# A change to a kernel

A Trainium2 kernel in Tile. Each change is traced through the code before it is run; then its result is given, and at the end why.

## The inputs

From the reference program:

~~~python
D_MODEL = 1024
BATCH = 1
SEQ = 1024
DEPTH = 1
MEM_LEN = 256
DIFF_HEADS = 8
DIFF_HEAD_DIM = 64
DIFF_WIDTH = DIFF_HEADS * 2 * DIFF_HEAD_DIM
Q_BLOCK = 128
RET_HEADS = 4
RET_KEY_DIM = 128
RET_VAL_DIM = 256
RET_QK_WIDTH = RET_HEADS * RET_KEY_DIM
RET_WIDTH = RET_HEADS * RET_VAL_DIM
RET_CHUNK = 128
LRU_WIDTH = D_MODEL
LRU_BLOCKS = 8
LRU_BLOCK_W = LRU_WIDTH // LRU_BLOCKS
CONV_WIDTH = 4
LRU_C = 8.0
N_BRANCH = 3
XA_HEADS = 4
XA_HEAD_DIM = 128
XA_WIDTH = XA_HEADS * XA_HEAD_DIM
D_FF = 4 * D_MODEL
IN_WIDTHS = (DIFF_WIDTH, DIFF_WIDTH, DIFF_WIDTH, RET_QK_WIDTH, RET_QK_WIDTH, RET_WIDTH, RET_WIDTH, LRU_WIDTH, LRU_WIDTH, N_BRANCH * D_MODEL)
IN_COLS = 3 * DIFF_WIDTH + 2 * RET_QK_WIDTH + 2 * RET_WIDTH + 2 * LRU_WIDTH + N_BRANCH * D_MODEL
kernel_name = 'hybrid_diffattn_retention_rglru_gated'
~~~

The reference program's inputs, by name, type and shape:

~~~text
x: float32 [1, 1024, 1024]
mem: float32 [1, 256, 1024]
norm_mix: float32 [1, 1024]
w_in: float32 [1, 1024, 11264]
diff_lq1: float32 [1, 64]
diff_lk1: float32 [1, 64]
diff_lq2: float32 [1, 64]
diff_lk2: float32 [1, 64]
diff_subln: float32 [1, 128]
lru_conv_w: float32 [1, 4, 1, 1024]
lru_conv_b: float32 [1, 1024]
lru_wa: float32 [1, 8, 128, 128]
lru_ba: float32 [1, 1024]
lru_wx: float32 [1, 8, 128, 128]
lru_bx: float32 [1, 1024]
lru_lambda: float32 [1, 1024]
w_branch: float32 [1, 3, 1024, 1024]
w_out: float32 [1, 1024, 1024]
norm_xattn: float32 [1, 1024]
norm_mem: float32 [1, 1024]
xa_wq: float32 [1, 1024, 512]
xa_wkv: float32 [1, 1024, 1024]
xa_wo: float32 [1, 512, 1024]
norm_mlp: float32 [1, 1024]
mlp_w1: float32 [1, 1024, 4096]
mlp_w2: float32 [1, 4096, 1024]
norm_final: float32 [1024]
~~~

## The kernel

This version passes the check below. Parts that the changes do not touch are left out, as marked.

~~~python
import math
from contextlib import ExitStack
import numpy as np
import concourse.bass as bass
import concourse.tile as tile
from concourse import mybir
F32 = mybir.dt.float32
F32R = mybir.dt.float32r
AF = mybir.ActivationFunctionType
ALU = mybir.AluOpType
AX = mybir.AxisListType
PSUM = bass.MemoryType.PSUM
DRAM = bass.MemoryType.DRAM
P = 128
S = 1024
D = 1024
KT = 8
HB = 512
MEM = 256
# ... lines 20 to 26 left out
NV = V_LAM + 8
def f32(ap):
    return ap.bitcast(F32)
class Split:
    def __init__(self, hi, lo):
        self.hi, self.lo = hi, lo
    def __getitem__(self, key):
        return Split(self.hi[key], self.lo[key])
# ... lines 35 to 41 stand in the diff
        nc.tensor.matmul(ps, lhsT=lhs.hi, rhs=rhs.lo, start=False, stop=False)
        nc.tensor.matmul(ps, lhsT=lhs.lo, rhs=rhs.hi, start=False, stop=stop)
    def mmk(self, ps, pairs):
        n = len(pairs)
        for i, (l, r) in enumerate(pairs):
            self.mm3(ps, l, r, i == 0, i == n - 1)
    def split(self, dst, src, lo_engine=None):
        ins = self.nc.scalar.copy(dst.hi, src)
        (lo_engine or self.nc.vector).tensor_tensor(dst.lo, src, f32(dst.hi), op=ALU.subtract)
        return ins
    def after(self, key, ins):
        prev = self.last.get(key)
        if prev is not None:
            self.tc.add_manual_dep(
# ... lines 56 to 88 stand in the diff
        return g
    def setup(self):
        nc, tc, a, ctx = self.nc, self.tc, self.a, self.ctx
        self.const = ctx.enter_context(tc.tile_pool(name="const", bufs=1))
        self.small = ctx.enter_context(tc.tile_pool(name="small", bufs=4))
        self.stage = ctx.enter_context(tc.tile_pool(name="stage", bufs=3))
        self.wpool = ctx.enter_context(tc.tile_pool(name="wpool", bufs=4))
        self.dram = ctx.enter_context(tc.tile_pool(name="dram", bufs=1, space=DRAM))
        self.ps = ctx.enter_context(tc.tile_pool(name="ps", bufs=2, space=PSUM))
# ... lines 98 to 103 stand in the diff
        self.ident, self.ones, self.tril, self.negm = (cm[:, i, :] for i in range(4))
        self.mhalf = self.const.tile([P, 8], F32, name="mhalf")
        nc.gpsimd.memset(self.mhalf, -0.5)
        self.vec = self.const.tile([P, NV], F32, name="vec")
        self.eps5 = self.const.tile([P, 1], F32, name="eps5")
# ... lines 109 to 117 stand in the diff
        nc.vector.tensor_reduce(l2, pr, axis=AX.X, op=ALU.add)
        nc.scalar.activation(l2, l2, AF.Exp)
        lam = sm.tile([1, 1], F32, name="lam")
        nc.vector.tensor_tensor(lam, l2[:, 0:1], l2[:, 1:2], op=ALU.subtract)
        nc.vector.tensor_scalar(lam, lam, -1.0, -(0.8 - 0.6), op0=ALU.mult, op1=ALU.add)
        lp = self.ps.tile([P, HB], F32, tag="mm", name="lp")
        nc.tensor.matmul(lp[:, 0:1], lhsT=self.ones[0:1, :], rhs=lam, start=True, stop=True)
        self.nlam = sm.tile([P, 1], F32, name="nlam")
        nc.vector.tensor_copy(self.nlam, lp[:, 0:1])
        self.sub8 = sm.tile([P, 1], F32, name="sub8")
        nc.vector.tensor_scalar(self.sub8, self.vec[:, V_SUB:V_SUB + 1], 1.0 - (0.8 - 0.6), None, op0=ALU.mult)
        lam8 = self.vec[:, V_LAM:V_LAM + 8]
        t = [sm.tile([P, 8], F32, name=f"sp{i}") for i in range(4)]
        nl, z, u, sr = t
        nc.vector.tensor_scalar(nl, lam8, -1.0, None, op0=ALU.mult)
        nc.vector.tensor_tensor(z, lam8, nl, op=ALU.max)
        nc.scalar.activation(z, z, AF.Exp, scale=-1.0)
        nc.vector.tensor_scalar(u, z, 2.0, None, op0=ALU.add)
        nc.vector.reciprocal(u, u)
        nc.vector.tensor_tensor(z, z, u, op=ALU.mult)
        nc.vector.tensor_tensor(u, z, z, op=ALU.mult)
        nterm = 9
        nc.vector.tensor_scalar(sr, u, 1.0 / (2 * nterm + 1), 1.0 / (2 * nterm - 1), op0=ALU.mult, op1=ALU.add)
        for k in range(nterm - 2, -1, -1):
            nc.vector.tensor_tensor(sr, sr, u, op=ALU.mult)
            nc.vector.tensor_scalar(sr, sr, 1.0 / (2 * k + 1), None, op0=ALU.add)
        nc.vector.tensor_tensor(sr, sr, z, op=ALU.mult)
        nc.vector.tensor_scalar(sr, sr, 2.0, None, op0=ALU.mult)
        nc.vector.tensor_scalar(nl, nl, 0.0, None, op0=ALU.max)
        nc.vector.tensor_tensor(sr, sr, nl, op=ALU.add)
        self.sp4 = sm.tile([P, 8], F32, name="sp4")
        self.spm8 = sm.tile([P, 8], F32, name="spm8")
        nc.vector.tensor_scalar(self.sp4, sr, 4.0, None, op0=ALU.mult)
# ... lines 151 to 172 stand in the diff
        ps = self.ps.tile([P, 2, 256], F32, tag="mm", name="psg")
        for j in range(2):
            self.mmk(ps[:, j, :], [(self.hs(2 * pr + j, kt), self.wg[kt // 4][:, kt % 4, :]) for kt in range(KT)])
        self.nc.scalar.activation(self.sg[h][:, 2 * pr:2 * pr + 2, :], ps, AF.Silu)
    def ret_proj(self, h, n, c):
# ... lines 178 to 180 left out
        ps = self.ps.tile([P, HB], F32, tag="mm", name="psq")
# ... lines 182 to 184 left out
        for j in range(2):
            w = self.rdec[:, n, h, j:j + 1]
            src = ps[:, j * P:(j + 1) * P]
# ... lines 188 to 194 left out
        ks = rp.tile([P, 2, P], F32R, tag="ks", name="ks", bufs=3)
# ... lines 196 to 198 left out
    def ret_trans(self, h, n, c):
        tp = self.rps.tile([P, 2, P], F32, tag="tp", name="tpr", bufs=2)
# ... lines 201 to 217 left out
            kv = self.rps.tile([P, 256], F32, tag="kv", name="kv")
# ... lines 219 to 228 left out
    def ret_out(self, h, n, c):
# ... lines 230 to 236 left out
        rs = self.small.tile([P, 1], F32, tag="rsr", name="rsr")
# ... lines 238 to 240 left out
        nc.vector.tensor_scalar(on, on, rs, None, op0=ALU.mult)
# ... lines 242 to 244 left out
        tpo = self.rps.tile([P, 2, P], F32, tag="tp", name="tpo", bufs=2)
# ... lines 246 to 253 left out
    def retention(self):
        self.ret_consts()
        stages = [self.ret_proj, self.ret_trans, self.ret_state, self.ret_out, self.ret_store]
        cs = [(h, n, {}) for h in range(4) for n in range(8)]
        for t in range(len(cs) + len(stages) - 1):
            if t < len(cs) and cs[t][1] == 0:
                for pr in range(4):
                    self.ret_gate(cs[t][0], pr)
            for k, f in enumerate(stages):
                if 0 <= t - k < len(cs):
# ... lines 264 to 269 stand in the diff
        self.sin = rp.tile([P, 8, P], F32, name="sin")
        self.rdec = rp.tile([P, 8, 4, 2], F32, name="rdec")
        nc.scalar.dma_start(self.rdec, a["rdec"])
# ... lines 273 to 279 stand in the diff
        vs = [Split(v[:, 0], v[:, 1]) for v in vs]
        self.vd[2 * pr], self.vd[2 * pr + 1] = vs
        for sp in range(4):
            ps = self.ps.tile([P, 2, 2, P], F32, tag="mm", name="psv")
            for j in range(2):
                self.mmk(ps[:, j].rearrange("p a b -> p (a b)"),
                         [(self.hs(2 * sp + j, kt), wv[kt // 4][:, kt % 4, :]) for kt in range(KT)])
# ... lines 287 to 294 left out
        for half in range(2):
            ps = self.ps.tile([P, HB], F32, tag="mm", name="psk")
# ... lines 297 to 302 left out
        for half in range(2):
            ps = self.ps.tile([P, HB], F32, tag="mm", name="psk")
# ... lines 305 to 317 left out
            sc = aps.tile([P, 2 * HB], F32, tag="sc", name="sc", bufs=2)
# ... lines 319 to 322 left out
            mx = self.small.tile([P, 1], F32, tag="mx", name="mx")
# ... lines 324 to 349 left out
            self.oTd = self.aps.tile([P, HB], F32, tag="oT", name="oT")
# ... lines 351 to 362 left out
        oT = self.oTd
# ... lines 364 to 367 left out
        nc.scalar.activation(sq, ms, AF.Ln, bias=self.eps5, scale=1.0 / P)
        nc.scalar.activation(sq, sq, AF.Exp, scale=-0.5)
        od = ap.tile([P, HB], F32, tag="od", name="od", bufs=2)
        nc.vector.scalar_tensor_tensor(od, oT, self.sub8, sq, op0=ALU.mult, op1=ALU.mult)
# ... lines 372 to 374 left out
        for _ in self.diff_v(0):
            pass
        for _ in self.diff_qk(0):
# ... lines 378 to 406 left out
        st = lp.tile([P, KT, P], F32, tag="lst", name="lst", bufs=1)
# ... lines 408 to 412 left out
    def lru(self, n, lp, lps):
        nc, a, vec = self.nc, self.a, self.vec
        col = lambda base, t=0: vec[:, base + 8 * t + n:base + 8 * t + n + 1]
        w = self.weight(a["w_lru"][n, 0], 8)
        lx = lp.tile([P, S + 3], F32, tag="lx", name="lx")
        nc.gpsimd.memset(lx[:, 0:3], 0.0)
        for half in range(2):
            ps = self.ps.tile([P, HB], F32, tag="mm", name="psl")
# ... lines 421 to 426 left out
        xs = lp.tile([P, 2, S], F32R, tag="xcs", name="xcs")
        xs = Split(xs[:, 0, :], xs[:, 1, :])
# ... lines 429 to 431 left out
        for half in range(2):
            ps = self.ps.tile([P, HB], F32, tag="mm", name="psl")
# ... lines 434 to 437 left out
        for dst, lw, vb in ((r, self.lwa, V_BA), (g, self.lwx, V_BX)):
            for half in range(2):
                sl = slice(half * HB, (half + 1) * HB)
# ... lines 441 to 444 left out
        nc.scalar.activation(t, r, AF.Tanh, scale=self.sp4[:, n:n + 1])
        nc.scalar.activation(r, r, AF.Exp, scale=self.spm8[:, n:n + 1])
# ... lines 447 to 453 left out
    def gates(self, count, pool, tag):
        nc = self.nc
        for _ in range(count):
            i = self.gate_order[self.n_gates]
            self.n_gates += 1
            w = self.weight(self.a["w_gate"][i], 8)
            for half in range(2):
                ps = self.ps.tile([P, HB], F32, tag="mm", name="psg")
                self.proj_T(w, half, ps)
                s = pool.tile([P, HB], F32, tag=tag, name="gs", bufs=2)
# ... lines 464 to 474 stand in the diff
                self.after("wdma", self.nc.sync.dma_start(st, src[kt * P:(kt + 1) * P, :]))
                self.after("wsplit", self.split(oT[kt], st, self.nc.gpsimd if kt % 2 else self.nc.vector))
                yield
        return oT, load()
    def branch(self, order, i, oT, bw, bps, nxt, first=0, mT=None):
        nc, a = self.nc, self.a
        for n in range(8):
            rows = slice(n * P, (n + 1) * P)
            grow = slice((i * 8 + n) * P, (i * 8 + n + 1) * P)
            wb = self.weight(a["w_br"][i * 8 + n], 8)
            for half in range(2):
                sl = slice(half * HB, (half + 1) * HB)
# ... lines 487 to 489 left out
                if order > 0:
                    pv = bw.tile([P, HB], F32, tag="pv", name="pv", bufs=3)
                    nc.sync.dma_start(pv, (self.acc0, self.acc1)[order - 1][rows, sl])
                ps = bps.tile([P, HB], F32, tag="b", name="psb", bufs=3)
                self.mmk(ps, [(wb[:, kt, :], oT[kt][:, sl]) for kt in range(KT)])
                y = bw.tile([P, HB], F32, tag="y", name="y", bufs=3)
                nc.vector.tensor_tensor(y, ps, sg, op=ALU.mult)
                if order > 0:
                    nc.vector.tensor_tensor(y, y, pv, op=ALU.add)
# ... lines 499 to 542 stand in the diff
            self.mmk(ps[:, 0:MEM], [(w[:, kt, :], hm[:, kt, :]) for kt in range(KT)])
            self.split(self.xK[:, h, :], ps[:, 0:MEM])
        w = [self.weight(a["w_xv"][u], 2) for u in range(4)]
        for m in range(2):
            ps = self.ps.tile([P, HB], F32, tag="mm", name="psxv")
            self.mmk(ps, [(hm[:, kt, m * P:(m + 1) * P], w[kt // 2][:, kt % 2, :]) for kt in range(KT)])
            self.split(self.xV[:, m, :], ps)
# ... lines 550 to 685 stand in the diff
                for st, _ in enumerate(self.norm_x(work, nps)):
                    if st == 1:
# ... lines 688 to 729 stand in the diff
    c = np.ascontiguousarray
    def units(w, kts):
        k, n = w.shape
        return c(w.reshape(k // (P * kts), kts, P, n).transpose(0, 2, 1, 3)).reshape(k // (P * kts), P, kts * n)
    def cols(w, width, kts):
        k, n = w.shape
# ... lines 736 to 741 left out
    dq, dk, dv, rq, rk, rv, rg, lx, ly, gt = (w[:, o[i]:o[i + 1]] for i in range(10))
    eo = lambda t: t.reshape(D, 4, 64, 2).transpose(0, 1, 3, 2).reshape(D, 4, P)
    ret = np.concatenate([eo(rq), eo(rk), rv.reshape(D, 4, 256)], axis=2).reshape(D, 4 * 512)
    col = lambda v: v.reshape(-1, P).T
    vec = np.concatenate([col(diff_subln[0]), col(lru_conv_w[0]), col(lru_conv_b[0]), col(lru_ba[0]), col(lru_bx[0]),
# ... lines 747 to 750 left out
    cs, sn = np.cos(phase), np.sin(phase)
# ... lines 752 to 787 left out
~~~

## The check

Each version is built for the chip and then run in the instruction-level simulator with its race detector on. The run must end, and the outputs must be finite and agree with the reference within bounds. A version can fail by a data race, a semaphore race, a deadlock, NaN or inf, wrong values, a read of memory that it has not written, or a refusal by the build. The simulator fills memory that was never written with NaN and refuses most reads of bytes that still belong to an earlier tile. Tile gives a tile its slot at its first write; tiles of one tag take their slots in the order in which the code first writes them, while other ready work may be reordered; a deadlock over slots is found when the kernel is built. The race detector takes semaphore waits and drains, with what follows from them, as order. Queue order serves between TensorE's matmuls and transposes, except in the row-tile case below; on another engine it does not order a compute instruction's write after an earlier compute instruction's read, whatever the distance. It also counts as data races, when nothing orders them, two engines on one PSUM bank and 32-partition quadrant, reads included; two matmuls from different row tiles of one tiling mode into one bank and quadrant; and two Pool instructions in which different Q7 cores both read or both write the same 16 partitions, the cores being counted from each operand's start partition. A wait on an engine's compute instruction covers its earlier compute instructions. Most reads of SBUF or PSUM bytes last written under another tensor's name are refused, padding included.

## Change 1, to the kernel above

~~~diff
--- before.py
+++ after.py
@@ -35,7 +35,7 @@
 class Kernel:
     def __init__(self, tc, a, out, ctx):
         self.tc, self.nc, self.a, self.out, self.ctx = tc, tc.nc, a, out, ctx
-        self.last = {}
+        self.last, self.put_off = {}, []
     def mm3(self, ps, lhs, rhs, start, stop):
         nc = self.nc
         nc.tensor.matmul(ps, lhsT=lhs.hi, rhs=rhs.hi, start=start, stop=False)
@@ -56,33 +56,42 @@
                 ins.ins, prev.ins.name, mybir.DependencyInfo(mybir.DependencyClass.NoSync, mybir.DependencyReason.DATA),
                 reason="program order")
         self.last[key] = ins
-    def weight(self, unit, kts, pool=None, tag="w", wbufs=2, dst=None):
+    def weight(self, unit, kts, pool=None, tag="w", wbufs=2, dst=None, lo=None):
         st = self.stage.tile([P, D], F32, tag="st", name="st")
         self.after("wdma", self.nc.sync.dma_start(st, unit))
         w = dst
         if dst is None:
             w = (pool or self.wpool).tile([P, 2, D], F32R, tag=tag, name=tag, bufs=None if pool is None else wbufs)
         s = Split(w[:, 0, :], w[:, 1, :])
-        self.after("wsplit", self.split(s, st, self.nc.gpsimd))
+        self.after("wsplit", self.split(s, st, lo or self.nc.gpsimd))
         return Split(*[p.rearrange("p (k c) -> p k c", k=kts) for p in (s.hi, s.lo)])
     def rstd(self, dst, src, scale, eps):
         g = self.nc.gpsimd
         g.tensor_scalar(dst, src, scale, eps, op0=ALU.mult, op1=ALU.add)
         g.tensor_tensor(dst, dst, self.mhalf[:, : dst.shape[-1]], op=ALU.pow)
-    def norm_T(self, xt, gain, dst, work, psum, tag):
+    def norm_rows(self, xt, gain, work, bufs=2):
         nc = self.nc
-        xs = work.tile([P, D], F32, tag="xs", name="xs")
+        xs = work.tile([P, D], F32, tag="xs", name="xs", bufs=bufs)
         ss = self.small.tile([P, 1], F32, tag="ss", name="ss", bufs=4)
         nc.scalar.activation(xs, xt, AF.Square, accum_out=ss)
         rs = self.small.tile([P, 1], F32, tag="rs", name="rs", bufs=4)
         self.rstd(rs, ss, 1.0 / D, 1e-6)
         nc.vector.scalar_tensor_tensor(xs, xt, rs, gain, op0=ALU.mult, op1=ALU.mult)
+        return xs
+    def rows_T(self, xs, dst, psum):
         for q in range(2):
-            tp = psum.tile([P, 4, P], F32, tag=tag, name="tp", bufs=2)
+            tp = psum.tile([P, 4, P], F32, tag="tp", name="tp", bufs=2)
             for k in range(4):
                 kt = 4 * q + k
-                nc.tensor.transpose(tp[:, k, :], xs[:, kt * P:(kt + 1) * P], self.ident)
-            self.split(dst[:, 4 * q:4 * q + 4, :], tp)
+                self.nc.tensor.transpose(tp[:, k, :], xs[:, kt * P:(kt + 1) * P], self.ident)
+            self.split(dst[q], tp)
+    def later(self, f=None, depth=1):
+        if f is not None:
+            self.put_off.append(f)
+        while len(self.put_off) > (depth if f is not None else max(0, len(self.put_off) - 1)):
+            self.put_off.pop(0)()
+            if f is None:
+                break
     def gain(self, pool, row):
         g = pool.tile([P, D], F32, tag="gain", name="gain")
         self.nc.sync.dma_start(g, self.a["gains"][row:row + 1, :].partition_broadcast(P))
@@ -98,6 +107,7 @@
         dr = lambda n, shape: self.dram.tile(shape, F32, name=n)
         self.orT, self.odT, self.olT = dr("orT", [D, S]), dr("odT", [D, S]), dr("olT", [D, S])
         self.acc0, self.acc1, self.gsp = dr("acc0", [D, S]), dr("acc1", [D, S]), dr("gsp", [3 * D, S])
+        self.h1 = self.dram.tile([8, 7, P, 2, HB], F32, name="h1")
         self.x2, self.x3 = dr("x2", [S, D]), dr("x3", [S, D])
         cm = self.const.tile([P, 4, P], F32, name="cm")
         nc.scalar.dma_start(cm, a["cmat"])
@@ -109,9 +119,9 @@
         nc.gpsimd.memset(self.eps5, 1e-5)
     def scalars(self):
         nc, a, sm = self.nc, self.a, self.const
-        nc.scalar.dma_start(self.vec, a["vec"])
+        self.after("wdma", nc.sync.dma_start(self.vec, a["vec"]))
         lq = sm.tile([1, 4, 64], F32, name="lq")
-        nc.scalar.dma_start(lq, a["dlam"])
+        self.after("wdma", nc.sync.dma_start(lq, a["dlam"]))
         pr = sm.tile([1, 2, 64], F32, name="pr")
         nc.vector.tensor_tensor(pr, lq[:, 0::2, :], lq[:, 1::2, :], op=ALU.mult)
         l2 = sm.tile([1, 2], F32, name="l2")
@@ -151,22 +161,22 @@
         nc.vector.tensor_scalar(self.spm8, sr, -8.0, None, op0=ALU.mult)
     def norm_x(self, work, psum):
         nc = self.nc
-        g = self.gain(work, 0)
         self.hT = []
         for half in range(2):
-            t = self.slotA.tile([P, 2, KT, HB], F32R, tag="sA", name="hT")
-            self.hT.append(Split(t[:, 0], t[:, 1]))
+            self.hT.append([self.block(self.slotA) for _ in range(2)])
         for st in range(8):
             xt = work.tile([P, D], F32, tag="xt", name="xt", bufs=6)
-            nc.sync.dma_start(xt, self.a["x"][st * P:(st + 1) * P, :])
+            self.after("wdma", nc.sync.dma_start(xt, self.a["x"][st * P:(st + 1) * P, :]))
+            if st == 0:
+                g = self.gain(work, 0)
             c = (st % 4) * P
-            self.norm_T(xt, g, self.hT[st // 4][:, :, c:c + P], work, psum, "tp")
+            self.rows_T(self.norm_rows(xt, g, work, 3), [b[:, :, c:c + P] for b in self.hT[st // 4]], psum)
             yield
     def hs(self, st, kt):
         c = (st % 4) * P
-        return self.hT[st // 4][:, kt, c:c + P]
+        return self.hT[st // 4][kt // 4][:, kt % 4, c:c + P]
     def ret_gate_weights(self, h):
-        self.wg = [self.weight(self.a["w_rg"][h, u], 4) for u in range(2)]
+        self.wg = [self.weight(self.a["w_rg"][h, u], 4, lo=self.nc.vector if h == 0 else None) for u in range(2)]
     def ret_gate(self, h, pr):
         if pr == 0:
             self.sg[h] = self.rp.tile([P, 8, 256], F32, tag="sg", name="sg", bufs=2)
@@ -264,6 +274,8 @@
                     f(*cs[t - k])
             if t < len(cs) and cs[t][1] == 1 and cs[t][0] < 3:
                 self.ret_gate_weights(cs[t][0] + 1)
+            if t == 12:
+                self.scalars()
     def ret_consts(self):
         nc, rp, a = self.nc, self.rp, self.a
         self.cos = rp.tile([P, 8, P], F32, name="cos")
@@ -273,7 +285,7 @@
         nc.scalar.dma_start(self.cos, a["cos"])
         nc.scalar.dma_start(self.sin, a["sin"])
     def proj_T(self, w, half, ps):
-        self.mmk(ps, [(w[:, kt, :], self.hT[half][:, kt, :]) for kt in range(KT)])
+        self.mmk(ps, [(w[:, kt, :], self.hT[half][kt // 4][:, kt % 4, :]) for kt in range(KT)])
     def diff_v(self, pr):
         wv = [self.weight(self.a["w_dv"][pr, u], 4) for u in range(2)]
         vs = [self.ap.tile([P, 2, 8, P], F32R, tag="v", name="vd", bufs=3) for _ in range(2)]
@@ -464,11 +476,11 @@
                 nc.vector.tensor_copy(s, ps)
                 nc.sync.dma_start(self.gsp[i * P:(i + 1) * P, half * HB:(half + 1) * HB], s)
                 yield
-    def load_oT(self, src, slots, tag):
+    def load_oT(self, src, slots):
         oT = []
-        for q in range(2):
-            t = slots.tile([P, 4, 2, S], F32R, tag=tag, name="oTs")
-            oT += [Split(t[:, k, 0, :], t[:, k, 1, :]) for k in range(4)]
+        for q in range(4):
+            t = slots.tile([P, 2, 2, S], F32R, tag="s", name="oTs")
+            oT += [Split(t[:, k, 0, :], t[:, k, 1, :]) for k in range(2)]
         def load():
             for kt in range(KT):
                 st = self.stage.tile([P, D], F32, tag="st", name="sto")
@@ -499,44 +511,45 @@
                 if order < 2:
                     nc.sync.dma_start((self.acc0, self.acc1)[order][rows, sl], y)
                 else:
-                    self.split(mT[half][:, n, :], y)
+                    self.split(mT[half][n // 4][:, n % 4, :], y)
             if n >= first and nxt is not None:
                 for _ in range(2):
                     next(nxt, None)
     def w_out(self, half, mT, w, hx, work, psum, g):
         nc, a = self.nc, self.a
-        xts = []
-        for cb in range(2):
-            for j in range(4):
-                st = 4 * half + j
-                if cb == 0:
-                    xt = work.tile([P, D], F32, tag="xt", name="xt2", bufs=4)
-                    nc.sync.dma_start(xt, a["x"][st * P:(st + 1) * P, :])
-                    xts.append(xt)
+        for j in range(4):
+            rows = slice((4 * half + j) * P, (4 * half + j + 1) * P)
+            xt = work.tile([P, D], F32, tag="xt", name="xt2", bufs=2)
+            nc.sync.dma_start(xt, a["x"][rows, :])
+            for cb in range(2):
                 ps = self.ps.tile([P, HB], F32, tag="mm", name="pso")
-                self.mmk(ps, [(mT[half][:, kt, j * P:(j + 1) * P], w[cb][kt // 2][:, kt % 2, :]) for kt in range(KT)])
+                self.mmk(ps, [(mT[half][kt // 4][:, kt % 4, j * P:(j + 1) * P], w[cb][kt // 2][:, kt % 2, :]) for kt in range(KT)])
                 sl = slice(cb * HB, (cb + 1) * HB)
-                nc.vector.tensor_tensor(xts[j][:, sl], xts[j][:, sl], ps, op=ALU.add)
-                if cb == 1:
-                    nc.sync.dma_start(self.x2[st * P:(st + 1) * P, :], xts[j])
-                    self.norm_T(xts[j], g, hx[:, :, j * P:(j + 1) * P], work, psum, "tp")
-    def slot(self, pool, tag):
-        return pool.tile([P, 2, KT, HB], F32R, tag=tag, name="slot")
-    def mem_path(self, work, psum):
-        nc, a = self.nc, self.a
-        kv = self.slotB.tile([P, 4, 2, D], F32R, tag="sB", name="kvox")
+                nc.vector.tensor_tensor(xt[:, sl], xt[:, sl], ps, op=ALU.add)
+            nc.sync.dma_start(self.x2[rows, :], xt)
+            xs = self.norm_rows(xt, g, work)
+            self.later(lambda xs=xs, j=j: self.rows_T(xs, [b[:, :, j * P:(j + 1) * P] for b in hx], psum))
+    def block(self, pool):
+        t = pool.tile([P, 2, 4, HB], F32R, tag="s", name="block")
+        return Split(t[:, 0], t[:, 1])
+    def mem_slot(self):
+        kv, hm = (self.slotB.tile([P, 2, 2, D], F32R, tag="s", name="kvox") for _ in range(2))
         K, V = kv[:, 0].rearrange("p t (h m) -> p t h m", m=MEM), kv[:, 1].rearrange("p t (m e) -> p t m e", e=HB)
         self.xK, self.xV = Split(K[:, 0], K[:, 1]), Split(V[:, 0], V[:, 1])
-        self.ox = [Split(kv[:, 2 + t // 2, t % 2].rearrange("p (c e) -> p c e", e=HB), None) for t in range(4)]
-        hi, lo = kv[:, 2], kv[:, 3]
-        hm = Split(hi.rearrange("p a (k m) -> p (a k) m", m=MEM), lo.rearrange("p a (k m) -> p (a k) m", m=MEM))
-        ov = Split(hi.rearrange("p a (k m) -> p (a k) m", m=HB), lo.rearrange("p a (k m) -> p (a k) m", m=HB))
-        self.ox = ov
+        view = lambda t, m: t.rearrange("p a (k m) -> p (a k) m", m=m)
+        self.hm, ox = (Split(view(hm[:, 0], m), view(hm[:, 1], m)) for m in (MEM, HB))
+        self.ox = [ox]
+    def mem_norm(self, work):
         g = self.gain(work, 2)
+        self.mxs = []
         for m in range(2):
-            xt = work.tile([P, D], F32, tag="xt", name="xtm", bufs=4)
-            nc.sync.dma_start(xt, a["mem"][m * P:(m + 1) * P, :])
-            self.norm_T(xt, g, hm[:, :, m * P:(m + 1) * P], work, psum, "tp")
+            xt = work.tile([P, D], F32, tag="xt", name="xtm", bufs=2)
+            self.nc.sync.dma_start(xt, self.a["mem"][m * P:(m + 1) * P, :])
+            self.mxs.append(self.norm_rows(xt, g, work))
+    def mem_path(self, psum):
+        nc, a, hm = self.nc, self.a, self.hm
+        for m in range(2):
+            self.rows_T(self.mxs[m], [hm[:, 4 * q:4 * q + 4, m * P:(m + 1) * P] for q in range(2)], psum)
         for h in range(4):
             w = self.weight(a["w_xk"][h], 8)
             ps = self.ps.tile([P, HB], F32, tag="mm", name="psxk")
@@ -550,136 +563,326 @@
     def xa_q(self, half, h, c):
         w = self.weight(self.a["w_xq"][h], 8)
         ps = self.ps.tile([P, HB], F32, tag="mm", name="psxq")
-        self.mmk(ps, [(w[:, kt, :], self.hx[half][:, kt, :]) for kt in range(KT)])
-        u = (4 * half + h) % 3
+        self.mmk(ps, [(w[:, kt, :], self.hx[half][kt // 4][:, kt % 4, :]) for kt in range(KT)])
+        u = h
         c["q"] = Split(self.xt_q[:, u, 0, :], self.xt_q[:, u, 1, :])
         self.split(c["q"], ps)
-    def xa_scores(self, half, h, c):
+    def xa_scores(self, half, h, c, sp):
         nc = self.nc
         scale = 128.0 ** -0.5
-        c["p"] = []
-        for sp in range(2):
-            sc = self.xps.tile([P, 2, MEM], F32, tag="sc", name="scx", bufs=2)
-            for j in range(2):
-                s = (2 * sp + j) * P
-                self.mm3(sc[:, j, :], c["q"][:, s:s + P], self.xK[:, h, :], True, True)
-            mx = self.small.tile([P, 2], F32, tag="mxx", name="mxx")
-            nc.vector.tensor_reduce(mx, sc, axis=AX.X, op=ALU.max, negate=True)
-            nc.vector.tensor_scalar(mx, mx, scale, None, op0=ALU.mult)
-            p = self.xw.tile([P, 2, MEM], F32, tag="px", name="px", bufs=3)
-            l = self.small.tile([P, 2], F32, tag="lx", name="lxs")
-            for j in range(2):
-                nc.scalar.activation(p[:, j, :], sc[:, j, :], AF.Exp, bias=mx[:, j:j + 1], scale=scale, accum_out=l[:, j:j + 1])
-            nc.vector.reciprocal(l, l)
-            for j in range(2):
-                nc.vector.tensor_scalar(p[:, j, :], p[:, j, :], l[:, j:j + 1], None, op0=ALU.mult)
-            c["p"].append(p)
-    def xa_trans(self, half, h, c):
+        sc = self.xps.tile([P, 2, MEM], F32, tag="sc", name="scx", bufs=2)
+        for j in range(2):
+            s = (2 * sp + j) * P
+            self.mm3(sc[:, j, :], c["q"][:, s:s + P], self.xK[:, h, :], True, True)
+        mx = self.small.tile([P, 2], F32, tag="mxx", name="mxx")
+        nc.vector.tensor_reduce(mx, sc, axis=AX.X, op=ALU.max, negate=True)
+        nc.vector.tensor_scalar(mx, mx, scale, None, op0=ALU.mult)
+        if sp == 0:
+            c["p"] = self.xw.tile([P, 4, MEM], F32, tag="ts", name="px", bufs=2)
+        p = c["p"][:, 2 * sp:2 * sp + 2, :]
+        l = self.small.tile([P, 2], F32, tag="lx", name="lxs")
+        for j in range(2):
+            nc.scalar.activation(p[:, j, :], sc[:, j, :], AF.Exp, bias=mx[:, j:j + 1], scale=scale, accum_out=l[:, j:j + 1])
+        nc.vector.reciprocal(l, l)
+        for j in range(2):
+            nc.vector.tensor_scalar(p[:, j, :], p[:, j, :], l[:, j:j + 1], None, op0=ALU.mult)
+    def xa_trans(self, half, h, c, sp):
         u = h % 2
         c["pT"] = Split(self.xt_p[:, u, 0], self.xt_p[:, u, 1])
-        for sp in range(2):
-            tp = self.xps.tile([P, 2, 2, P], F32, tag="tp", name="tpx")
-            for m in range(2):
-                for j in range(2):
-                    self.nc.tensor.transpose(tp[:, m, j, :], c["p"][sp][:, j, m * P:(m + 1) * P], self.ident)
-            self.split(c["pT"][:, :, sp * 256:(sp + 1) * 256], tp.rearrange("p m j c -> p m (j c)"))
+        tp = self.xps.tile([P, 2, 2, P], F32, tag="tp", name="tpx")
+        for m in range(2):
+            for j in range(2):
+                self.nc.tensor.transpose(tp[:, m, j, :], c["p"][:, 2 * sp + j, m * P:(m + 1) * P], self.ident)
+        self.split(c["pT"][:, :, sp * 256:(sp + 1) * 256], tp.rearrange("p m j c -> p m (j c)"))
     def xa_av(self, half, h, c):
         av = self.xps.tile([P, HB], F32, tag="av", name="av", bufs=1)
         self.mmk(av, [(self.xV[:, m, h * P:(h + 1) * P], c["pT"][:, m, :]) for m in range(2)])
-        self.split(self.ox[:, h, :], av)
-    def xa_out(self, half, hf, work, g):
-        nc, a = self.nc, self.a
-        w = [[self.weight(a["w_xo"][cb, u], 2) for u in range(2)] for cb in range(2)]
-        for j in range(4):
-            st = 4 * half + j
-            xt = work.tile([P, D], F32, tag="xt", name="xt3", bufs=4)
-            nc.sync.dma_start(xt, self.x2[st * P:(st + 1) * P, :])
-            for cb in range(2):
-                ps = self.ps.tile([P, HB], F32, tag="mm", name="psxo")
-                self.mmk(ps, [(self.ox[:, kt, j * P:(j + 1) * P], w[cb][kt // 2][:, kt % 2, :]) for kt in range(4)])
-                sl = slice(cb * HB, (cb + 1) * HB)
-                nc.vector.tensor_tensor(xt[:, sl], xt[:, sl], ps, op=ALU.add)
+        self.split(self.ox[half][:, h, :], av)
+    def xa_out(self, st, cb, g):
+        nc, half, j = self.nc, st // 4, st % 4
+        if cb == 0:
+            self.xts[st] = self.xw.tile([P, D], F32, tag="xt", name="xt3", bufs=2)
+            nc.sync.dma_start(self.xts[st], self.x2[st * P:(st + 1) * P, :])
+        xt = self.xts[st]
+        ps = self.ps.tile([P, HB], F32, tag="mm", name="psxo")
+        self.mmk(ps, [(self.ox[half][:, kt, j * P:(j + 1) * P], self.wo[cb][kt // 2][:, kt % 2, :]) for kt in range(4)])
+        sl = slice(cb * HB, (cb + 1) * HB)
+        nc.vector.tensor_tensor(xt[:, sl], xt[:, sl], ps, op=ALU.add)
+        if cb == 1:
             nc.sync.dma_start(self.x3[st * P:(st + 1) * P, :], xt)
-            self.norm_T(xt, g, hf[:, :, j * P:(j + 1) * P], work, self.xps, "tp")
-            yield
+            xs = self.norm_rows(xt, g, self.xw)
+            self.later(lambda: self.mlp_rows(xs, st), 9)
+    def mlp_rows(self, xs, st):
+        nc, v, hf = self.nc, self.nc.vector, self.hf
+        col = slice(st // 2 * P, (st // 2 + 1) * P)
+        b = {k: t[:, :, col] for k, t in hf.items()}
+        tps = [self.tps() for _ in range(2)]
+        for q, tp in enumerate(tps):
+            for k in range(4):
+                kt = 4 * q + k
+                nc.tensor.transpose(tp[:, k, :], xs[:, kt * P:(kt + 1) * P], self.ident)
+        if st % 2 == 0:
+            self.split(b["B11"], tps[0])
+            self.split(b["B21"], tps[1])
+            return
+        t12, t22 = tps
+        T = [self.xw.tile([P, 2, 4, P], F32, tag="ts", name="mt", bufs=2) for _ in range(2)]
+        T = [T[i // 2][:, i % 2] for i in range(4)]
+        sub = lambda o, x, y, eng=v: eng.tensor_tensor(o, x, y, op=ALU.subtract)
+        self.split(b["B22"], t22)
+        nc.scalar.copy(T[2], t12)
+        sub(T[2], t22, T[2])
+        sub(T[0], t12, f32(b["B11"].hi))
+        sub(T[0], T[0], f32(b["B11"].lo))
+        sub(T[1], t22, T[0])
+        for i in (2, 0, 1):
+            self.split(b[f"T{i + 1}"], T[i], nc.gpsimd)
+        if st > 4:
+            sub(T[3], f32(b["B21"].hi), T[1], nc.gpsimd)
+            nc.gpsimd.tensor_tensor(T[3], T[3], f32(b["B21"].lo), op=ALU.add)
+            self.split(b["T4"], T[3], nc.gpsimd)
+    def mlp_t4(self, i):
+        g, col = self.nc.gpsimd, slice(i * P, (i + 1) * P)
+        b = {k: t[:, :, col] for k, t in self.hf.items()}
+        t = self.xw.tile([P, 2, 4, P], F32, tag="ts", name="mt4", bufs=2)
+        for x, p in ((0, "hi"), (1, "lo")):
+            g.tensor_tensor(t[:, x], f32(getattr(b["B21"], p)), f32(getattr(b["T2"], p)), op=ALU.subtract)
+        g.tensor_tensor(t[:, 0], t[:, 0], t[:, 1], op=ALU.add)
+        self.split(b["T4"], t[:, 0], g)
     def xattn(self, hx, work, psum):
         self.hx, self.xw, self.xps = hx, work, psum
-        tmp = self.slotA.tile([P, 8, D], F32R, tag="sA", name="xtmp")
-        self.xt_q = tmp[:, 0:3].rearrange("p u (t c) -> p u t c", t=2)
-        self.xt_p = tmp[:, 4:8].rearrange("p (u t) (m c) -> p u t m c", u=2, m=2)
+        q, pT = (self.slotA.tile([P, 4, D], F32R, tag="s", name="xtmp") for _ in range(2))
+        self.xt_q = q.rearrange("p u (t c) -> p u t c", t=2)
+        self.xt_p = pT.rearrange("p (u t) (m c) -> p u t m c", u=2, m=2)
+        cs = [(half, h, {}) for half in range(2) for h in range(4)]
+        Q, AV = (lambda u, f=f: f(*cs[u]) for f in (self.xa_q, self.xa_av))
+        def SC(u):
+            for sp in range(2):
+                if u < 8:
+                    self.xa_scores(*cs[u], sp)
+                if u > 0:
+                    self.xa_trans(*cs[u - 1], sp)
+        Q(0)
+        self.later()
+        Q(1)
+        Q(2)
+        self.mem_path(psum)
         g = self.gain(work, 3)
-        stages = [self.xa_q, self.xa_scores, self.xa_trans, self.xa_av]
-        cs = [(half, h, {}) for half in range(2) for h in range(4)]
-        hf, out = [], None
-        for t in range(len(cs) + len(stages) - 1):
-            for k, f in enumerate(stages):
-                if 0 <= t - k < len(cs):
-                    half, h, _ = cs[t - k]
-                    if f == self.xa_av and half == 1 and h == 0:
-                        for _ in out:
-                            pass
-                    f(*cs[t - k])
-                    if f == self.xa_av and h == 3:
-                        s = self.slot(*((self.slotB, "sB") if half == 0 else (self.slotA, "sA")))
-                        hf.append(Split(s[:, 0], s[:, 1]))
-                        out = self.xa_out(half, hf[-1], work, g)
-                        for _ in out:
-                            pass
-            if out is not None:
-                next(out, None)
-        for _ in out:
-            pass
-        return hf
-    def mlp1(self, fs, hf, h1, mw):
+        SC(0)
+        Q(3)
+        for u in range(1, 6):
+            SC(u)
+            if u < 5:
+                Q(u + 3)
+            if u > 1:
+                AV(u - 2)
+        self.wo = [[self.weight(self.a["w_xo"][cb, u], 2) for u in range(2)] for cb in range(2)]
+        self.ox.append(self.block(self.slotB))
+        self.hf = {"B11": self.block(self.slotB)}
+        self.hf.update({k: self.block(self.slotA) for k in ("B21", "B22", "T1", "T2")})
+        self.hf["T3"] = self.block(self.slotB)
+        self.tps = lambda: psum.tile([P, 4, P], F32, tag="tp", name="tpm")
+        self.xts = {}
+        for i in range(4):
+            for cb in range(2):
+                self.xa_out(i, cb, g)
+            if i > 0:
+                self.later()
+            if i < 3:
+                SC(i + 6)
+            AV(i + 4)
+        return g
+    def xa_last(self, g):
+        self.tps = lambda: self.mps.tile([P, 4, P], F32, tag="p", name="tpm", bufs=6)
+        self.hf["T4"] = self.block(self.slotB)
+        for i, (st, cb) in enumerate(((4, 0), (4, 1), (5, 0), (5, 1), (6, 0), (7, 0), (6, 1), (7, 1))):
+            self.xa_out(st, cb, g)
+            if i in (1, 3, 5):
+                self.later()
+            if i in (2, 4):
+                self.mlp_t4(i // 2 - 1)
+    LEFT = {1: "A11", 2: "A12", 3: "S4", 4: "A22", 5: "S1", 6: "S2", 7: "S3"}
+    RIGHT = {1: "B11", 2: "B21", 3: "B22", 4: "T4", 5: "T1", 6: "T2", 7: "T3"}
+    ORDER = (1, 2, 6, 7, 5, 4, 3)
+    H1 = ("B11", "T3", "B21", "B22", "T1", "T2", "T4")
+    def left(self, raw, s1, s2, s4, eng):
+        tt = lambda o, x, y, op: eng.tensor_tensor(o, x, y, op=op)
+        tt(s1, raw["A21"], raw["A22"], ALU.add)
+        tt(raw["A21"], raw["A11"], raw["A21"], ALU.subtract)
+        tt(s2, s1, raw["A11"], ALU.subtract)
+        tt(s4, raw["A12"], s2, ALU.subtract)
+        raw.update(S1=s1, S2=s2, S4=s4, S3=raw["A21"])
+    def w1_raw(self, p):
+        raw = {}
+        for i in range(2):
+            st = self.stage.tile([P, D], F32, tag="st", name="st")
+            self.after("wdma", self.nc.sync.dma_start(st, self.a["w_1"][2 * p + i]))
+            for j in range(2):
+                raw[f"A{i + 1}{j + 1}"] = st[:, j * HB:(j + 1) * HB]
+        self.left(raw, *(self.sraw[:, 3 * (p % 2) + i, :] for i in range(3)), self.nc.vector)
+        return raw
+    def w1_unit(self, src):
+        if self.n_units % 2 == 0:
+            self.utile = self.wpool.tile([P, 2, 2, HB], F32R, tag="w", name="wu")
+        t = self.utile[:, self.n_units % 2]
+        self.n_units += 1
+        u = Split(t[:, 0], t[:, 1])
+        self.after("wsplit", self.split(u, src, self.nc.gpsimd))
+        return Split(*[x.rearrange("p (k c) -> p k c", k=4) for x in (u.hi, u.lo)])
+    def mlp1(self, p, k, c):
+        nc, v, hf = self.nc, self.nc.vector, self.hf
+        if k == 1:
+            c["w"] = self.w1_raw(p)
+        u = self.w1_unit(c["w"][self.LEFT[k]])
+        r = hf[self.RIGHT[k]]
+        ps = self.mps.tile([P, HB], F32, tag="p", name="ps1", bufs=6)
+        self.mmk(ps, [(u[:, kt, :], r[:, kt, :]) for kt in range(4)])
+        c[k] = ps
+        tt = lambda o, x, y, op=ALU.add: v.tensor_tensor(o, x, y, op=op)
+        def ready(name, *needs):
+            ok = name not in c and all(n in c for n in needs)
+            if ok:
+                c[name] = True
+            return ok
+        def tile(name, tag):
+            if name not in c:
+                c[name] = self.xw.tile([P, 2, HB], F32, tag=tag, name=name, bufs=2)
+            return c[name]
+        def out(o, x):
+            tt(o, x, c["t"][:, 1 if any(x is c.get(i) for i in (4, 5)) else 0])
+            v.scalar_tensor_tensor(o, o, 0.0, o, op0=ALU.max, op1=ALU.mult)
+        if ready("u1", 1):
+            nc.scalar.copy(tile("t", "xs")[:, 0], c[1])
+        if ready("c11", 2, "u1"):
+            out(tile("ha", "xt")[:, 0], c[2])
+        if ready("u2", 6, "c11"):
+            tt(c["t"][:, 0], c[6], c["t"][:, 0])
+        if ready("u3", 7, "u2"):
+            tt(c["t"][:, 1], c[7], c["t"][:, 0])
+        if ready("c22", 5, "u3"):
+            out(tile("hb", "ts")[:, 1], c[5])
+            tt(c["t"][:, 0], c[5], c["t"][:, 0])
+        if ready("c21", 4, "u3"):
+            out(tile("hb", "ts")[:, 0], c[4])
+        if ready("c12", 3, "c22"):
+            out(c["ha"][:, 1], c[3])
+        if ready("end", "c11", "c21", "c22", "c12"):
+            a, b = c["ha"], c["hb"]
+            t, t4 = self.xw.tile([P, 2, HB], F32, tag="ts", name="ht", bufs=2), self.sraw[:, 6 + p % 2, :]
+            tt(t[:, 0], a[:, 1], a[:, 0], ALU.subtract)
+            tt(a[:, 1], b[:, 1], a[:, 1], ALU.subtract)
+            tt(t[:, 1], b[:, 1], t[:, 0], ALU.subtract)
+            tt(t4, b[:, 0], t[:, 1], ALU.subtract)
+            dst = self.h1[p // 2][:, :, p % 2, :]
+            for i, x in enumerate((a, b, t)):
+                nc.sync.dma_start(dst[2 * i:2 * i + 2].rearrange("u p c -> p u c"), x)
+            nc.sync.dma_start(dst[6], t4)
+    def w2_raw(self, c):
+        t = self.slotB.tile([P, 4, D], F32, tag="s", name="w2")
+        self.after("wdma", self.nc.sync.dma_start(t, self.a["w_2"][4 * c:4 * c + 4].rearrange("f p d -> p f d")))
+        raw = {f"A{i + 1}{j + 1}": t[:, j::2, i * HB:(i + 1) * HB] for i in range(2) for j in range(2)}
+        self.left(raw, *(self.xw.tile([P, 2, HB], F32, tag=t, name="s2", bufs=2) for t in ("xt", "xt", "ts")), self.nc.gpsimd)
+        return raw
+    def w2_unit(self, src):
+        t = self.wpool.tile([P, 2, 2, HB], F32R, tag="w", name="wu")
+        u = Split(t[:, 0], t[:, 1])
+        self.after("wsplit", self.split(u, src, self.nc.gpsimd))
+        return u
+    def h1_unit(self, c, name):
+        if self.n_units % 2 == 0:
+            self.utile = self.slotB.tile([P, 2, 2, 2, HB], F32R, tag="s", name="hu")
+        t = self.utile[:, self.n_units % 2]
+        self.n_units += 1
+        st = self.stage.tile([P, 2, HB], F32, tag="st", name="sth")
+        self.after("wdma", self.nc.sync.dma_start(st, self.h1[c, self.H1.index(name)]))
+        u = Split(t[:, 0], t[:, 1])
+        self.split(u, st)
+        return u
+    def mlp2(self, c, acc, mps, gf):
+        nc, v, g = self.nc, self.nc.vector, self.nc.gpsimd
+        first, last = c == 0, c == 7
+        def add(k, x, st, eng=v):
+            eng.tensor_tensor(acc[k][:, st, :], acc[k][:, st, :], x if isinstance(x, bass.AP) else acc[x][:, st, :], op=ALU.add)
+        raw = self.w2_raw(c)
+        if last:
+            for st in range(4):
+                add(3, 5, st, g)
+        for k in (1, 2, 4, 5, 7, 6, 3) if first else (1, 6, 7, 2, 4, 5, 3):
+            w, h = self.w2_unit(raw[self.LEFT[k]]), self.h1_unit(c, self.RIGHT[k])
+            if first and k in (1, 4):
+                for i, s, d in ((2, 0, 0), (4, 0, 1), (5, 1, 1)) if k == 1 else ((3, 1, 0),):
+                    x3 = self.x3.rearrange("(t s p) c -> s p t c", s=2, p=P)
+                    nc.sync.dma_start(acc[i], x3[s][:, :, d * HB:(d + 1) * HB])
+                if k == 4:
+                    g.tensor_tensor(acc[3], acc[3], acc[5], op=ALU.subtract)
+            for st in range(4):
+                ps = mps.tile([P, HB], F32, tag="m2", name="ps2")
+                self.mmk(ps, [(h[:, r, st * P:(st + 1) * P], w[:, r, :]) for r in range(2)])
+                if first and k in (1, 6, 7):
+                    nc.scalar.copy(acc[k][:, st, :], ps)
+                else:
+                    add(k, ps, st)
+                if not last:
+                    continue
+                if k == 1:
+                    add(6, 1, st)
+                    add(2, 1, st, g)
+                elif k == 6:
+                    add(7, 6, st)
+                    add(3, 6, st, g)
+                elif k == 7:
+                    add(4, 7, st)
+                    add(5, 7, st, g)
+                elif k == 5:
+                    add(3, ps, st)
+                self.out_rows(st, k, acc[k][:, st, :], gf)
+    def out_rows(self, st, k, x, gf):
         nc = self.nc
-        w = {f: self.weight(self.a["w_1"][f], 8) for f in fs}
-        for f in fs:
-            self.h1[f] = h1[f % 4]
-        order = [(f, half) for half in range(2) for f in fs] if fs[0] == 0 else [(f, half) for f in fs for half in range(2)]
-        for f, half in order:
-            sl = slice(half * HB, (half + 1) * HB)
-            ps = self.ps.tile([P, HB], F32, tag="mm", name="ps1")
-            self.mmk(ps, [(w[f][:, kt, :], hf[half][:, kt, :]) for kt in range(KT)])
-            r = mw.tile([P, HB], F32, tag="rl", name="rl", bufs=2)
-            nc.scalar.activation(r, ps, AF.Relu)
-            nc.vector.tensor_tensor(r, r, r, op=ALU.mult)
-            self.split(self.h1[f][:, sl], r, nc.gpsimd)
-    def mlp(self, hf, mw, mps):
-        nc, a = self.nc, self.a
-        NB, NF = 2, 32
-        t = self.slotA.tile([P, 8, D], F32, tag="sA", name="acc")
-        acc = [t[:, st, :] for st in range(8)]
-        t = self.slotB.tile([P, 4, 2, D], F32R, tag="sB", name="h1")
-        h1 = [Split(t[:, f, 0, :], t[:, f, 1, :]) for f in range(4)]
-        for st in range(8):
-            nc.sync.dma_start(acc[st], self.x3[st * P:(st + 1) * P, :])
-        gf = self.gain(mw, 4)
-        self.h1 = {}
-        self.mlp1(range(0, NB), hf, h1, mw)
-        for b in range(NF // NB):
-            if (b + 1) * NB < NF:
-                self.mlp1(range((b + 1) * NB, (b + 2) * NB), hf, h1, mw)
-            fs = range(b * NB, (b + 1) * NB)
-            w2 = {f: self.weight(a["w_2"][f], 1) for f in fs}
-            for st in range(8):
-                for cb in range(2):
-                    sl = slice(cb * HB, (cb + 1) * HB)
-                    ps = mps.tile([P, HB], F32, tag="m2", name="ps2")
-                    self.mmk(ps, [(self.h1[f][:, st * P:(st + 1) * P], w2[f][:, 0, sl]) for f in fs])
-                    nc.vector.tensor_tensor(acc[st][:, sl], acc[st][:, sl], ps, op=ALU.add)
-                if (b + 1) * NB == NF:
-                    xs = mw.tile([P, D], F32, tag="xs", name="xsf", bufs=2)
-                    ss = self.small.tile([P, 1], F32, tag="ss", name="ssf", bufs=4)
-                    nc.scalar.activation(xs, acc[st], AF.Square, accum_out=ss)
-                    rs = self.small.tile([P, 1], F32, tag="rs", name="rsf", bufs=4)
-                    self.rstd(rs, ss, 1.0 / D, 1e-6)
-                    nc.vector.scalar_tensor_tensor(xs, acc[st], rs, gf, op0=ALU.mult, op1=ALU.mult)
-                    nc.sync.dma_start(self.out[st * P:(st + 1) * P, :], xs)
+        if k in (2, 5):
+            o = (k == 5) * HB
+            xs = self.xw.tile([P, D], F32, tag=("ts", "xs")[st % 2], name="xsf", bufs=2)
+            ss = self.small.tile([P, 2], F32, tag="ssf", name="ssf", bufs=8)
+            nc.scalar.activation(xs[:, o:o + HB], x, AF.Square, accum_out=ss[:, 0:1])
+            nc.gpsimd.tensor_tensor(xs[:, o:o + HB], x, gf[:, o:o + HB], op=ALU.mult)
+            self.rows[k, st] = (xs, ss, o)
+        elif k in (4, 3):
+            xs, ss, o = self.rows[{4: 2, 3: 5}[k], st]
+            row = (2 * st + (k == 3)) * P
+            n = HB - o
+            nc.scalar.activation(xs[:, n:n + HB], x, AF.Square, accum_out=ss[:, 1:2])
+            rs = self.small.tile([P, 1], F32, tag="rs", name="rsf", bufs=4)
+            nc.gpsimd.tensor_tensor(rs, ss[:, 0:1], ss[:, 1:2], op=ALU.add)
+            self.rstd(rs, rs, 1.0 / D, 1e-6)
+            nc.scalar.activation(xs[:, o:o + HB], xs[:, o:o + HB], AF.Copy, scale=rs)
+            nc.sync.dma_start(self.out[row:row + P, o:o + HB], xs[:, o:o + HB])
+            nc.vector.scalar_tensor_tensor(xs[:, n:n + HB], x, rs, gf[:, n:n + HB], op0=ALU.mult, op1=ALU.mult)
+            nc.sync.dma_start(self.out[row:row + P, n:n + HB], xs[:, n:n + HB])
+    def mlp_in(self):
+        self.n_units = 0
+        self.sraw = self.slotB.tile([P, 8, HB], F32, tag="s", name="sraw")
+        cs = [{}, {}]
+        for p, k in [(p, k) for k in (1, 2, 3, 7, 6) for p in range(2)] + [(0, 5), (0, 4), (1, 5), (1, 4)]:
+            self.mlp1(p, k, cs[p])
+            self.later()
+        for p in range(2, 16):
+            c = {}
+            for k in self.ORDER:
+                self.mlp1(p, k, c)
+    def mlp_out(self, mps):
+        nc = self.nc
+        self.n_units, self.rows, acc = 0, {}, {}
+        for ks in ((1, 2), (4, 5), (7, 6), (3,)):
+            t = self.slotA.tile([P, 2, 4, HB], F32, tag="s", name="acc")
+            for i, k in enumerate(ks):
+                acc[k] = t[:, i]
+        gf = self.gain(self.xw, 4)
+        for c in range(8):
+            self.mlp2(c, acc, mps, gf)
     def run(self):
         tc, nc, a = self.tc, self.nc, self.a
         pool = lambda name, bufs=1, side="right", **kw: tc.tile_pool(name=name, bufs=bufs, side=side, reuse_waits="tile", **kw)
         self.setup()
-        with pool("slotA", bufs=2, side="left") as self.slotA:
+        with pool("slotA", bufs=4, side="left") as self.slotA:
             self.sg = {}
             self.n_gates, self.gate_order = 0, [b * 8 + n for b in (1, 0, 2) for n in range(8)]
             with pool("nx") as work, pool("nps", space=PSUM) as nps:
@@ -688,42 +891,43 @@
                         self.ret_gate_weights(0)
             with pool("ret") as self.rp, pool("rps", space=PSUM) as self.rps:
                 self.retention()
-            self.scalars()
             with pool("att") as self.ap, pool("aps", space=PSUM) as self.aps:
                 self.attention()
             with pool("lru", bufs=2) as lp, pool("lps", bufs=4, space=PSUM) as lps:
                 self.lwa, self.lwx = (self.lru_weights(a[k], lp, k) for k in ("w_la", "w_lx"))
                 for n in range(8):
                     self.lru(n, lp, lps)
-            with pool("slotB", bufs=2) as self.slotB:
+            with pool("slotB", bufs=4) as self.slotB:
                 with pool("bw") as bw, pool("bps", space=PSUM) as bps:
                     rest = self.gates(24 - self.n_gates, bw, "gs")
-                    oT1, load = self.load_oT(self.orT, self.slotB, "sB")
+                    oT1, load = self.load_oT(self.orT, self.slotB)
                     for k, _ in enumerate(rest):
                         if k >= 8:
                             next(load, None)
-                    oT0, load = self.load_oT(self.odT, self.slotA, "sA")
+                    oT0, load = self.load_oT(self.odT, self.slotA)
                     self.branch(0, 1, oT1, bw, bps, load)
-                    oT2, load = self.load_oT(self.olT, self.slotB, "sB")
+                    oT2, load = self.load_oT(self.olT, self.slotB)
                     self.branch(1, 0, oT0, bw, bps, load)
-                    mT = [Split(t[:, 0], t[:, 1]) for t in (self.slot(self.slotA, "sA"), self.slot(self.slotA, "sA"))]
+                    mT = [[self.block(self.slotA) for _ in range(2)] for _ in range(2)]
                     self.branch(2, 2, oT2, bw, bps, None, 0, mT)
                 with pool("work") as work:
                     with pool("xps", bufs=2, space=PSUM) as xps:
                         g = self.gain(work, 1)
-                        s = self.slot(self.slotB, "sB")
-                        hx = [Split(s[:, 0], s[:, 1])]
+                        hx = [[self.block(self.slotB) for _ in range(2)]]
                         w = [[self.weight(a["w_o"][0, u], 2) for u in range(4)]]
-                        wx = self.slotB.tile([P, 4, 2, D], F32R, tag="sB", name="wx")
-                        w.append([self.weight(a["w_o"][1, u], 2, dst=wx[:, u]) for u in range(4)])
+                        wx = [self.slotB.tile([P, 2, 2, D], F32R, tag="s", name="wx") for _ in range(2)]
+                        w.append([self.weight(a["w_o"][1, u], 2, dst=wx[u // 2][:, u % 2]) for u in range(4)])
                         self.w_out(0, mT, w, hx[0], work, xps, g)
-                        s = self.slot(self.slotA, "sA")
-                        hx.append(Split(s[:, 0], s[:, 1]))
+                        hx.append([self.block(self.slotA) for _ in range(2)])
                         self.w_out(1, mT, w, hx[1], work, xps, g)
-                        self.mem_path(work, xps)
-                        hf = self.xattn(hx, work, xps)
-                with pool("mw") as mw, pool("mps", bufs=4, space=PSUM) as mps:
-                    self.mlp(hf, mw, mps)
+                        self.mem_slot()
+                        self.mem_norm(work)
+                        g = self.xattn(hx, work, xps)
+                    with pool("mps", space=PSUM) as self.mps:
+                        self.xa_last(g)
+                        self.mlp_in()
+                    with pool("m2ps", bufs=6, space=PSUM) as m2ps:
+                        self.mlp_out(m2ps)
 def host_arrays(x, mem, norm_mix, w_in, diff_lq1, diff_lk1, diff_lq2, diff_lk2, diff_subln, lru_conv_w, lru_conv_b,
                 lru_wa, lru_ba, lru_wx, lru_bx, lru_lambda, w_branch, w_out, norm_xattn, norm_mem, xa_wq, xa_wkv, xa_wo,
                 norm_mlp, mlp_w1, mlp_w2, norm_final):
~~~

### Trace

1. The diff, hunk by hunk.
   - `put_off` list is added. `weight` gains `lo`. `norm_T` splits into `norm_rows` (tag "xs") and `rows_T` (PSUM tag "tp"), joined by `later`.
   - DRAM `h1` is added. The `scalars` loads move to sync, and the call moves to retention t == 12.
   - `norm_x`, `hs` and `proj_T` use two 16 KiB blocks per half. `load_oT` uses four 16 KiB tiles.
   - `w_out`, `mem_slot`, `mem_norm` and `mem_path` are reordered.
   - `xa_scores`/`xa_trans` work per `sp`. The probabilities become one [P,4,256] tile, tag "ts", bufs=2.
   - `xa_out`, `mlp_rows`, `mlp_t4` and `xa_last` build operand sums. They use tags "ts", "tp" and later "p".
   - The MLP becomes seven products per 2x2 block (`left`, `mlp1`, `mlp2`, `out_rows`).
   - `run`: slotA and slotB have four bufs. PSUM pools become xps, then mps (6), then m2ps (6).

2. Is the seven-product algebra right? S1=A21+A22, S2=S1-A11, S3=A11-A21, S4=A12-S2; T1=B12-B11, T2=B22-T1, T3=B22-B12, T4=B21-T2. Then C11=P1+P2, U2=P1+P6, U3=U2+P7, C21=U3+P4, C22=U3+P5, C12=U2+P5+P3. `out` picks `t[:, 1]` (U3) for products 4 and 5, and `t[:, 0]` otherwise. Before C12, `t[:, 0]` holds U2+P5. The signs agree.

3. PSUM budget. "mm" takes 2 banks. xps takes sc 2 + tp 2 + av 1 = 5, total 7. mps takes 6, total 8; m2ps takes 6, total 8. The Trainium skill's PSUM page gives 8 banks of 2 KiB, and each tile is at most 512 fp32. It fits.

4. SBUF in the late phase. slotA and slotB are 4 x 16 KiB each, as much as the former 2 x 32. Work holds xt, xs and ts at 2 x 4 KiB each, plus gain 4: 28 KiB. The old work pool held 30 KiB, so this is no growth over it.

5. Do two operands of one VectorE instruction come from PSUM? The skill's PSUM page says the second would read as zeros. `mlp_rows` does `nc.scalar.copy(T[2], t12)` first, then `sub(T[2], t22, T[2])`; the later subs take at most one PSUM tile each. In `mlp1`, each `tt` that reads a PSUM product pairs it with the SBUF tile `t`. In `mlp_rows`, GpSimd sees only `T[i]` and blocks, all in SBUF. Legal.

6. `later` by hand. With a function, it appends and pops while the length exceeds `depth`. Without one, it pops one entry, if any is queued, and breaks. `w_out` queues eight with depth 1, leaving one. `xattn` pops that after `Q(0)`. `mem_norm` holds two "xs" tiles while the `w_out` row is pending. The third "xs" gets its slot once that row's transposes run, and they need only "tp". That closes.

7. The tail loop of `xattn`, with `xa_out` queuing at depth 9 (never popping).
   - i=0: row 0 queued; `SC(6)` writes p6 and transposes p5; `AV(4)`.
   - i=1: row 1 queued; `later()` runs `mlp_rows` for row 0; `SC(7)` writes p7 and transposes p6; `AV(5)`.
   - i=2: row 2 queued; `later()` runs `mlp_rows` for row 1; only then does `SC(8)` transpose p7.
   - i=3: row 3 queued; row 2 popped; `AV(7)`.

8. Which "ts" slots are free when row 1 runs at i=2? p7 is `self.xw.tile([P, 4, MEM], F32, tag="ts", name="px", bufs=2)`, and its last readers are the transposes in `SC(8)`. It is still live. p6 was released after `SC(7)`. So one of two slots is free.

9. Row 1 is odd and asks for two "ts" tiles: `T = [self.xw.tile([P, 2, 4, P], F32, tag="ts", name="mt", bufs=2) for _ in range(2)]`. `T[2]` lies in the second tile and is written first, by the scalar copy. It takes p6's slot. `sub(T[0], t12, f32(b["B11"].hi))` is the first write of the other tile and, as long as the tile of `T[2]` holds p6's slot, has to have p7's slot.

10. Can p7 be released ahead of that? Its release requires `xa_trans(*cs[7], sp)` for both sp. Each writes `self.xps.tile([P, 2, 2, P], F32, tag="tp", name="tpx")`. `self.tps` also draws from `psum`, the same xps pool, with tag "tp" and two bufs. Tiles of a tag are first written in code order, so row 1's `t12` and `t22` occupy both slots before tpx of p7 can have one.

11. Can `t12` or `t22` be released? The last read of `t12` is `sub(T[0], t12, ...)`, the instruction blocked in step 9. The last read of `t22` is `sub(T[1], t22, T[0])`, which depends on it. So `T[0]` waits for p7, p7 for its transposes, those for a "tp" slot, and that slot for `T[0]`. The cycle closes. Moving ready work does not help, since no member of the cycle is ready.

12. Does a slotA resource give another exit? No: `T2`'s block needs a slot too, and slotA then holds B21, B22, q and pT. pT is read until `AV(7)`, which also depends on the transposes of p7. This only adds to the blockage.

13. Remaining pops. `xa_last` starts with row 3 pending and pops at i = 1, 3, 5: rows 3, 4, 5. Rows 6 and 7 are queued afterwards. `mlp_in` calls `self.mlp1(p, k, cs[p])` before `self.later()`, and (0, 1) reads `r[:, kt, :]` of B11, all 512 columns. Columns 384:512 are written only by row 6. That is a read of bytes this tile has not written, a second fault met only in a run.

14. Weighing. The slot cycle in steps 9 to 11 does not depend on timing and would be found while the kernel is built, ahead of the unwritten B11 read in step 13, which needs a run. The forecast is a deadlock over the "ts" and "tp" slots at row 1 of `mlp_rows`.

Verdict before the run: it deadlocks (chance of passing: 3 in 100).

### Result

The version read memory that it had not written, or went out of bounds.

~~~text
RuntimeError: Attempt to read data for sbuf tensor block_15044 (id: 1790) accessed memory that's potentially conflicting with
  - block_13558 (line 533, 
~~~

## Trying a fix

Step 13 found this fault. Line 533 is the `pool.tile` call in `block`, so it belongs to `block_13558`, the earlier tile; `block_15044` (id 1790) is likely B11. The message is cut after that line. The repair needs row 6 popped before product (0, 1).

~~~diff
--- before.py
+++ after.py
@@ -698,5 +698,5 @@
         for i, (st, cb) in enumerate(((4, 0), (4, 1), (5, 0), (5, 1), (6, 0), (7, 0), (6, 1), (7, 1))):
             self.xa_out(st, cb, g)
-            if i in (1, 3, 5):
+            if i in (1, 3, 5, 7):
                 self.later()
             if i in (2, 4):
~~~

The fourth pop runs row 6 after (7, 1), so B11 and B21 are full before products 1 and 2. Row 7 is popped after the first product, ahead of B22, T3, T2, T1 and T4. One of two "xs" slots is free for the first `t`, and two of six "p" slots suffice for row 6. The main risk is a further fault, such as the slot cycle of steps 9 to 11, though a refused read suggests that the build got past it. Chance of passing: 82 in 100.

The patched version passed the check.

The run confirms that a fourth pop clears the refused read and that no second fault was hidden; it does not single out which `block` tiles the message meant, and the patched version was not run on a chip. The patch cures the fault: row 6 is written before product (0, 1). It gives up the deferral of row 6 behind that product. Row 7 stays deferred, but behind product (0, 1) alone, where before it was popped after (1, 1). The printed lines show no other place to mend.

## Why change 1 failed

The code's rule decides the case: a product over all of B11 needs each 128-column piece written first. Tile orders a read behind writes traced before it, and a write traced later cannot supply it.

Before the change, `xa_out` called `norm_T`, which filled its columns at once, and `xattn` ran both generators to their end before it returned `hf` to `mlp`. A chip would be harmed too: by the code, the first product would use stale columns.

The trace in hindsight. Step 13 had the fault and its arithmetic right. Step 14 ranked it second, behind the cycle of steps 9 to 11.

That cycle did not form. The message comes from a simulator read, so the build finished, and the patched version passed with the "ts" and "tp" tiles and the tail loop of `xattn` untouched. Step 10 made it certain that both slots of tag "tp" go to row 1 of `mlp_rows` before the transposes of p7, and step 11 that nothing could then free one. The printed lines point to step 9: in row 1 the last reader of the tile of `T[2]` is the split into T3, which does not need `T[0]`, so that tile's slot can pass to `T[0]` while p7 is still live. The forecast in step 14 was therefore too strong, while step 13 needed only the count of appends and pops.

Step 12 lists B21, B22, q and pT as if they strengthened the cycle. They add no edge to the "tp" slots. It is also wrong that q is still held: its last readers are the scores in `SC(7)`, before row 1, so T1 can take its slot and only T2 waits for pT until `AV(7)`.

To carry over. Where a change defers producers through a queue such as `later`, count appends and pops up to the first consumer and compare with the columns that consumer reads. Do not rank a slot cycle built from several allocation assumptions above a missing write that program order alone proves.
